# A change to a kernel

A Trainium2 kernel in Tile for eight cores. Each change is traced through the code before it is run; then its result is given, and at the end why.

## The inputs

From the reference program:

~~~python
D_MODEL = 1024
BATCH = 1
SEQ = 512
DEPTH = 1
HEAD_DIM = 64
SSD_HEADS = 16
SSD_D_INNER = SSD_HEADS * HEAD_DIM
SSD_GROUPS = 4
SSD_STATE = 128
SSD_CONV = 4
SSD_CHUNK = 128
CONV_CH = SSD_D_INNER + 2 * SSD_GROUPS * SSD_STATE
ATT_HEADS = 16
ATT_D = ATT_HEADS * HEAD_DIM
DILATED_PATTERNS = ((128, 1), (512, 4), (2048, 16))
MIX_WIDTH = SSD_D_INNER + ATT_D
IN_PROJ_WIDTH = SSD_D_INNER + CONV_CH + SSD_HEADS + 3 * ATT_D
D_FF = 4 * D_MODEL
N_MOD = 6
EPS = 1e-6
kernel_name = 'hybrid_ssd_dilated_attn_block'
_first_inputs = setup_float32
~~~

The reference program's inputs, by name, type and shape, before any split over the cores:

~~~text
x: bfloat16 [1, 512, 1024]
c: bfloat16 [1, 1024]
norm1_w: bfloat16 [1, 1024]
norm2_w: bfloat16 [1, 1024]
w_ada: bfloat16 [1, 1024, 6144]
b_ada: bfloat16 [1, 6144]
w_in: bfloat16 [1, 1024, 6160]
conv_w: bfloat16 [1, 4, 2048]
conv_b: bfloat16 [1, 2048]
dt_bias: bfloat16 [1, 16]
a_log: bfloat16 [1, 16]
d_skip: bfloat16 [1, 16]
ssd_norm_w: bfloat16 [1, 1024]
q_norm_w: bfloat16 [1, 64]
k_norm_w: bfloat16 [1, 64]
attn_norm_w: bfloat16 [1, 1024]
w_out: bfloat16 [1, 2048, 1024]
w_ff1: bfloat16 [1, 1024, 4096]
w_ff2: bfloat16 [1, 4096, 1024]
~~~

## The kernel

This version passes the check below.

~~~python
from concourse import mybir
import concourse.bass as bass
A = mybir.AluOpType
F = mybir.ActivationFunctionType
X = mybir.AxisListType.X
bf = mybir.dt.bfloat16
f32 = mybir.dt.float32
f16 = mybir.dt.float16
i32 = mybir.dt.int32
u16 = mybir.dt.uint16
RG = [list(range(8))]
EPS = 1e-6
NEG = -1.0e30
def input_shard_spec():
    eight = ("core_a", "core_b", "hbm")
    return {
        "ssd_norm_w": (None, eight),
        "attn_norm_w": (None, eight),
        "dt_bias": (None, eight),
        "a_log": (None, eight),
        "d_skip": (None, eight),
        "w_out": (None, None, "hbm"),
        "w_ff1": (None, None, eight),
        "w_ff2": (None, None, "hbm"),
    }
def kernel(tc, ins, outs):
    nc = tc.nc
    V, S, G, T = nc.vector, nc.scalar, nc.gpsimd, nc.tensor
    out = outs[0]
    from contextlib import ExitStack
    es = ExitStack()
    pool = es.enter_context(tc.sbuf_pool(name="sb", bufs=1))
    wk = es.enter_context(tc.sbuf_pool(name="wk", bufs=2))
    ps = es.enter_context(tc.psum_pool(name="ps", bufs=1))
    early = es.enter_context(ExitStack())
    early.enter_context(tc.manual_schedule(engines={mybir.EngineType.PE, mybir.EngineType.DVE, mybir.EngineType.Activation}))
    S.preload_act_table_set("natural_log_exp_and_others")
    def bank(tag, shape=(128, 512), dt=f32, name=None):
        nb = {"big": 3, "tok": 3, "sm": 2}[tag]
        return ps.tile(list(shape), dt, tag=tag, bufs=nb, name=name or tag)
    def after(inst, src):
        tc.add_manual_dep(
            inst.ins, src.ins.name,
            mybir.DependencyInfo(mybir.DependencyClass.Sync, mybir.DependencyReason.DATA),
            reason="hold the load",
        )
    D = nc.sync
    prm = pool.tile([10, 128], bf, name="prm")
    prc = pool.tile([8, 128], bf, name="prc")
    prn = pool.tile([31, 128], bf, name="prn")
    w_ada = ins["w_ada"][0]
    b_ada = ins["b_ada"][0]
    w_in = ins["w_in"][0]
    xin = pool.tile([128, 4, 1024], bf, name="xin", tag="r0")
    def load_x(tb):
        D.dma_start(out=xin[:, tb, :], in_=ins["x"][0, tb * 128 : tb * 128 + 128, :])
    D.dma_start(out=prc[:, :], in_=ins["c"][0].rearrange("(k p) -> k p", p=128))
    for tb in range(4):
        load_x(tb)
    D.dma_start(out=prm[0:8, :], in_=ins["norm1_w"][0].rearrange("(k p) -> k p", p=128))
    pid = D.partition_id()
    c128 = pid * 128
    grp = pid // 2
    wad = pool.tile([128, 8, 256], bf, name="wad", tag="r4")
    D.dma_start(out=wad[:], in_=w_ada[:, bass.ds(pid * 256, 256)].rearrange("(k p) n -> p k n", p=128))
    D.dma_start(out=prm[8:10, :], in_=b_ada[bass.ds(pid * 256, 256)].rearrange("(j n) -> j n", j=2))
    D.dma_start(out=prn[27:31, :], in_=b_ada[bass.ds(pid * 512 + 2048, 512)].rearrange("(j n) -> j n", j=4))
    wch = pool.tile([128, 3, 8, 128], bf, name="wch")
    def load_ch(j, off):
        return D.dma_start(out=wch[:, j, :, :], in_=w_in[:, bass.ds(off, 128)].rearrange("(k p) n -> p k n", p=128))
    wtok = pool.tile([128, 2, 8, 2, 128], bf, name="wtok")
    def load_tok(j, off):
        return D.dma_start(out=wtok[:, j // 2, :, j % 2, :], in_=w_in[:, bass.ds(c128 + off, 128)].rearrange("(k p) n -> p k n", p=128))
    load_tok(0, 3088)
    load_tok(1, 4112)
    cw = ins["conv_w"][0]
    cb_ = ins["conv_b"]
    D.dma_start(out=prn[0:4, :], in_=cw[:, bass.ds(c128, 128)])
    D.dma_start(out=prn[4:8, :], in_=cw[:, bass.ds(grp * 128 + 1024, 128)])
    D.dma_start(out=prn[8:12, :], in_=cw[:, bass.ds(grp * 128 + 1536, 128)])
    D.dma_start(out=prn[12:13, :], in_=cb_[:, bass.ds(c128, 128)])
    D.dma_start(out=prn[13:15, :], in_=cb_[0].rearrange("(s n) -> s n", s=4)[2:4, bass.ds(grp * 128, 128)])
    hpar = pool.tile([128, 3, 2], bf, name="hpar")
    pooled = []
    for o, n_ in ((17, "q_norm_w"), (18, "k_norm_w")):
        pooled.append(G.dma_start(out=prn[o : o + 1, :].rearrange("o (d n) -> o d n", d=2), in_=ins[n_][:, :].unsqueeze(1).to_broadcast([1, 2, 64])))
    pooled.append(G.dma_start(out=prn[15:16, :], in_=ins["ssd_norm_w"][:, :]))
    pooled.append(G.dma_start(out=prn[16:17, :], in_=ins["attn_norm_w"][:, :]))
    pooled.append(G.dma_start(out=prn[19:27, :], in_=ins["norm2_w"][0].rearrange("(k p) -> k p", p=128)))
    for o, n_ in enumerate(("dt_bias", "a_log", "d_skip")):
        pooled.append(G.dma_start(out=hpar[:, o, :], in_=ins[n_][:, :].partition_broadcast(128)))
    held = [load_ch(0, c128 + 1024), load_ch(1, grp * 128 + 2048), load_tok(2, 5136), load_ch(2, grp * 128 + 2560)]
    wdt = pool.tile([128, 8, 2], bf, name="wdt")
    held.append(D.dma_start(out=wdt[:], in_=w_in[:, bass.ds(pid * 2 + 3072, 2)].rearrange("(k p) n -> p k n", p=128)))
    held.append(load_tok(3, 0))
    wae = pool.tile([128, 8, 512], bf, name="wae", tag="r1")
    big = [held[-2], held[-1]]
    for q in range(2):
        big.append(D.dma_start(
            out=wae[:, q * 4 : q * 4 + 4, :],
            in_=w_ada[q * 512 : q * 512 + 512, bass.ds(pid * 512 + 2048, 512)].rearrange("(k p) n -> p k n", p=128),
        ))
    xown = pool.tile([128, 512], bf, name="xown")
    D.dma_start(out=xown[:], in_=ins["x"][0, bass.ds(grp * 128, 128), bass.ds((pid % 2) * 512, 512)])
    wo = [pool.tile([128, 8, 512], bf, name=f"wo{q}") for q in range(2)]
    wov = ins["w_out"][0].rearrange("(k p) n -> p k n", p=128)
    for q in (1, 0):
        for e in range(2):
            big.append(D.dma_start(out=wo[q][:, e * 4 : e * 4 + 4, :], in_=wov[:, q * 8 + e * 4 : q * 8 + e * 4 + 4, :]))
    w1 = pool.tile([128, 8, 512], bf, name="w1")
    w1v = ins["w_ff1"][0].rearrange("(k p) n -> p k n", p=128)
    for e in range(2):
        big.append(D.dma_start(out=w1[:, e * 4 : e * 4 + 4, :], in_=w1v[:, e * 4 : e * 4 + 4, :]))
    w2 = pool.tile([128, 8, 4, 512], bf, name="w2")
    w2v = ins["w_ff2"][0].rearrange("(r j p) n -> p r j n", p=128, j=4)
    for j in range(4):
        for e in range(2):
            big.append(D.dma_start(out=w2[:, e * 4 : e * 4 + 4, j, :], in_=w2v[:, e * 4 : e * 4 + 4, j, :]))
    for a_, b_ in zip(big, big[2:]):
        after(b_, a_)
    idf = pool.tile([128, 128], f32, name="idf")
    G.memset(idf[:], 1.0)
    G.affine_select(out=idf[:], in_=idf[:], pattern=[[-1, 128]], compare_op=A.is_equal, fill=0.0, base=0, channel_multiplier=1)
    idb = pool.tile([128, 128], bf, name="idb")
    V.tensor_copy(idb[:], idf[:])
    idh = pool.tile([128, 128], f16, name="idh")
    V.tensor_copy(idh[:], idf[:])
    eps = pool.tile([128, 1], f32, name="eps")
    V.memset(eps[:], EPS)
    tri = pool.tile([128, 128], f32, name="tri")
    G.memset(tri[:], 1.0)
    G.affine_select(out=tri[:], in_=tri[:], pattern=[[1, 128]], compare_op=A.is_ge, fill=0.0, base=0, channel_multiplier=-1)
    trineg = pool.tile([128, 128], bf, name="trineg")
    trib = pool.tile([128, 128], bf, name="trib")
    V.tensor_copy(trib[:], tri[:])
    V.tensor_scalar(trineg[:], tri[:], -NEG, NEG, op0=A.mult, op1=A.add)
    ssx = pool.tile([128, 4], f32, name="ssx")
    rsx = pool.tile([128, 4], f32, name="rsx")
    xh = pool.tile([128, 4, 1024], f16, name="xh", tag="r2")
    junk = pool.tile([128, 1024], bf, name="junk")
    junk2 = pool.tile([128, 1024], bf, name="junk2", tag="y")
    xT = [bank("tok" if i == 3 else "big", (128, 2, 512), f16, f"xT{i}") for i in range(4)]
    def warm(a_, b_, n_):
        pw = bank("tok", name="pw")
        for i in range(n_):
            T.matmul(pw[:, 0 : b_.shape[1]], a_, b_, start=True, stop=True)
    def x_square(tb):
        if tb != 1:
            S.activation(junk[:], xin[:, tb, :], F.Square, accum_out=ssx[:, tb : tb + 1])
        else:
            V.tensor_tensor_reduce(junk2[:], xin[:, tb, :], xin[:, tb, :], 1.0, 0.0, A.mult, A.add, ssx[:, tb : tb + 1])
    def x_stat(tb):
        S.activation(rsx[:, tb : tb + 1], ssx[:, tb : tb + 1], F.Ln, scale=1.0 / 1024.0, bias=eps[:])
        S.activation(rsx[:, tb : tb + 1], rsx[:, tb : tb + 1], F.Exp, scale=-0.5)
    def x_rest(tb):
        if tb != 2:
            x_stat(tb)
        if tb != 2:
            V.tensor_scalar(xh[:, tb, :], xin[:, tb, :], rsx[:, tb : tb + 1], None, op0=A.mult)
        for k in range(8):
            T.transpose(xT[k // 2][:, k % 2, tb * 128 : tb * 128 + 128], xh[:, tb, k * 128 : k * 128 + 128], idh[:])
    nstream = [0]
    def exchange(dst, src, **kw):
        nstream[0] += 1
        with tc.collective(replica_groups=RG, shared_outs=[dst], sems=1, stream=f"x{nstream[0]}") as cc:
            (recv,) = cc.sems
            inc = cc.remote_dma_broadcast_einops(dst, src, remote_sem=recv, **kw)
            cc.wait_inc(recv, inc, acquire=[dst])
    def allgather(dst, src):
        exchange(dst, src, repeat="R p f -> S p R f")
    def alltoall(dst, src):
        exchange(dst, src, rearrange="R p S f -> S p R f")
    pcp = bank("sm", (128, 64), bf, "pcp")
    T.transpose(pcp[:, 0:8], prc[:, :], idb[0:8, 0:8])
    pa_ = pool.tile([128, 18], f32, name="pa_")
    V.tensor_copy(pa_[:, 0:8], pcp[:, 0:8])
    ce = pool.tile([128, 8], f32, name="ce")
    S.activation(ce[:], pa_[:, 0:8], F.Exp, scale=-1.0)
    V.tensor_scalar(ce[:], ce[:], 1e30, 1.0, op0=A.min, op1=A.add)
    V.reciprocal(ce[:], ce[:])
    ca = pool.tile([128, 8], f16, name="ca")
    V.tensor_tensor(ca[:], ce[:], pa_[:, 0:8], op=A.mult)
    rel = pool.tile([128, 128], i32, name="rel")
    rel_i = G.iota(rel[:], pattern=[[-1, 128]], base=128, channel_multiplier=1)
    for d in pooled:
        after(d, rel_i)
    mi = pool.tile([128, 2, 128], i32, name="mi", tag="tm1")
    V.tensor_scalar(mi[:, 0, :], rel[:], 3, None, op0=A.bitwise_and)
    V.tensor_scalar(mi[:, 1, :], rel[:], 15, None, op0=A.bitwise_and)
    mf = pool.tile([128, 2, 128], f32, name="mf", tag="tm0")
    V.tensor_scalar(mf[:], mi[:], 0.0, None, op0=A.is_equal)
    warm(idb[:], idb[:], 28)
    x_square(0)
    x_square(1)
    x_rest(0)
    x_square(2)
    x_rest(1)
    x_stat(2)
    x_square(3)
    mp = bank("sm", (128, 2), f32, "mp")
    for j in range(2):
        for k in range(8):
            T.matmul(mp[:, j : j + 1], wad[:, k, j * 128 : j * 128 + 128], ca[:, k : k + 1], start=k == 0, stop=k == 7)
    V.tensor_scalar(xh[:, 2, :], xin[:, 2, :], rsx[:, 2:3], None, op0=A.mult)
    T.transpose(pcp[:, 32:42], prm[:, :], idb[0:10, 0:10])
    V.tensor_copy(pa_[:, 8:18], pcp[:, 32:42])
    mo = pool.tile([128, 2], f32, name="mo")
    mo_i = V.tensor_tensor(mo[:], mp[:], pa_[:, 16:18], op=A.add)
    x_rest(2)
    x_rest(3)
    warm(xh[:, 3, 0:128], xh[:, 3, 0:256], 11)
    for d in held:
        after(d, mo_i)
    ma = pool.tile([128, 8, 2], f32, name="ma")
    allgather(ma[:], mo[:])
    mav = ma[:].rearrange("p r j -> p (r j)")
    q0 = pool.tile([128, 512], f16, name="q0")
    q1 = pool.tile([128, 512], f16, name="q1")
    kT = pool.tile([128, 512], f16, name="kT")
    G.memset(q0[64:128, :], 0.0)
    G.memset(q1[0:64, :], 0.0)
    vaug = pool.tile([128, 4, 2, 65], bf, name="vaug")
    G.memset(vaug[:, :, :, 64:65], 1.0)
    u = pool.tile([128, 3, 515], bf, name="u", tag="r5")
    G.memset(u[:, :, 0:3], 0.0)
    pc = pool.tile([128, 31], f32, name="pc")
    diag = pool.tile([128, 12, 128], bf, name="diag", tag="r6")
    wqk = pool.tile([128, 1], f32, name="wqk")
    ncb = pool.tile([128, 3], f32, name="ncb")
    aneg = pool.tile([128, 2], f32, name="aneg")
    dtb = pool.tile([128, 2], f32, name="dtb")
    dsk = pool.tile([128, 2], f32, name="dsk")
    def par_diag(b):
        for i in range(b * 4, b * 4 + 4):
            V.tensor_scalar(diag[:, i, :], idb[:], pc[:, i : i + 1], None, op0=A.mult)
    def par():
        pcq = bank("sm", (128, 64), bf, "pcq")
        T.transpose(pcq[:, 0:31], prn[:, :], idb[0:31, 0:31])
        V.tensor_copy(pc[:], pcq[:, 0:31])
        V.scalar_tensor_tensor(wqk[:], pc[:, 17:18], -0.125, pc[:, 18:19], op0=A.mult, op1=A.mult)
        V.tensor_scalar(ncb[:], pc[:, 12:15], -1.0, None, op0=A.mult)
        S.activation(aneg[:], hpar[:, 1, :], F.Exp)
        V.tensor_scalar(aneg[:], aneg[:], -1.0, None, op0=A.mult)
        V.tensor_copy(dtb[:], hpar[:, 0, :])
        V.tensor_copy(dsk[:], hpar[:, 2, :])
    g1 = pool.tile([128, 8], f32, name="g1")
    V.scalar_tensor_tensor(g1[:], mav[:, 8:16], 1.0, pa_[:, 8:16], op0=A.add, op1=A.mult)
    h1 = pool.tile([128, 8, 512], f16, name="h1", tag="r3")
    for k in (0, 2, 6, 1, 3, 4, 7, 5):
        src = xT[k // 2][:, k % 2, :]
        if k in (2, 3, 7):
            S.activation(h1[:, k, :], src, F.Identity, bias=mav[:, k : k + 1], scale=g1[:, k : k + 1])
        else:
            V.tensor_scalar(h1[:, k, :], src, g1[:, k : k + 1], mav[:, k : k + 1], op0=A.mult, op1=A.add)
    act = pool.tile([128, 3, 512], bf, name="act")
    ses = {}
    def ch_proj(b):
        pu = bank("big", name="pu")
        for k in range(8):
            T.matmul(pu[:], wch[:, b, k, :], h1[:, k, :], start=k == 0, stop=k == 7)
        if b != 1:
            S.copy(u[:, b, 3:515], pu[:])
        else:
            V.tensor_copy(u[:, b, 3:515], pu[:])
    def ch_conv(b):
        pv = bank("big", name="pv")
        for i in range(4):
            T.matmul(pv[:], diag[:, b * 4 + i, :], u[:, b, i : i + 512], start=i == 0, stop=i == 3)
        se = wk.tile([128, 512], f32, name="se", tag="w2k", bufs=3)
        S.activation(se[:], pv[:], F.Exp, bias=ncb[:, b : b + 1], scale=-1.0)
        V.tensor_scalar(se[:], se[:], 1e18, None, op0=A.min)
        ses[b] = (pv, se)
    def ch_silu(b):
        pv, se = ses[b]
        S.activation(se[:], se[:], F.Ln, bias=1.0)
        S.activation(se[:], se[:], F.Exp, scale=-1.0)
        V.scalar_tensor_tensor(act[:, b, :], pv[:], pc[:, 12 + b : 13 + b], se[:], op0=A.add, op1=A.mult)
    relf = pool.tile([128, 128], f32, name="relf")
    V.tensor_copy(relf[:], rel[:])
    cnt = pool.tile([128, 3, 128], f32, name="cnt", tag="yo")
    V.tensor_tensor(cnt[:, 0, :], mf[:, 0, :], mf[:, 1, :], op=A.add)
    V.scalar_tensor_tensor(cnt[:, 1, :], relf[:], 128.0, cnt[:, 0, :], op0=A.is_le, op1=A.add)
    V.tensor_scalar(cnt[:, 2, :], cnt[:, 0, :], 1.0, None, op0=A.add)
    V.scalar_tensor_tensor(cnt[:, 2, :], relf[:], 128.0, cnt[:, 2, :], op0=A.is_ge, op1=A.mult)
    mask = pool.tile([128, 4, 128], f32, name="mask")
    lc = pool.tile([128, 3, 128], f32, name="lc", tag="hst")
    V.tensor_scalar(lc[:], cnt[:], 1.0, None, op0=A.max)
    S.activation(lc[:], lc[:], F.Ln)
    V.tensor_scalar(cnt[:], cnt[:], 0.0, -NEG, op0=A.is_equal, op1=A.mult)
    V.tensor_tensor(mask[:, 1:4, :], cnt[:], lc[:], op=A.subtract)
    V.tensor_copy(mask[:, 0, :], mask[:, 1, :])
    dts = pool.tile([128, 4, 2], f32, name="dts")
    dta = pool.tile([128, 4, 2], f32, name="dta")
    dtt = pool.tile([128, 4, 2], f32, name="dtt")
    dtp = pool.tile([128, 2, 4, 2], bf, name="dtp")
    nacs = pool.tile([128, 4, 2], f32, name="nacs")
    eacs = pool.tile([128, 4, 2], f32, name="eacs")
    last = pool.tile([128, 4, 2], f32, name="last")
    lm = pool.tile([128, 2, 512], f32, name="lm", tag="r4")
    dec = pool.tile([128, 4, 2], f32, name="dec")
    cdec = pool.tile([128, 4, 2], f32, name="cdec")
    def dt_proj():
        ptd = bank("sm", (128, 8), f32, "ptd")
        for tb in range(4):
            for k in range(8):
                T.matmul(ptd[:, tb * 2 : tb * 2 + 2], h1[:, k, tb * 128 : tb * 128 + 128], wdt[:, k, :], start=k == 0, stop=k == 7)
        V.tensor_tensor(dts[:], ptd[:].rearrange("p (t h) -> p t h", h=2), dtb[:].unsqueeze(1).to_broadcast([128, 4, 2]), op=A.add)
        V.tensor_scalar(dtt[:], dts[:], -1.0, None, op0=A.mult)
        V.tensor_tensor(dtt[:], dtt[:], dts[:], op=A.min)
        S.activation(dtt[:], dtt[:], F.Exp)
        S.activation(dtt[:], dtt[:], F.Ln, bias=1.0)
        V.scalar_tensor_tensor(dts[:], dts[:], 0.0, dtt[:], op0=A.max, op1=A.add)
        V.tensor_tensor(dta[:], dts[:], aneg[:].unsqueeze(1).to_broadcast([128, 4, 2]), op=A.mult)
        V.tensor_copy(dtp[:, 0], dta[:])
        V.tensor_tensor(dtp[:, 1], dta[:], dtp[:, 0], op=A.subtract)
    def decay():
        pac = bank("sm", (128, 8), f32, "pac")
        for e in range(2):
            T.matmul(pac[:], trib[:], dtp[:, e].rearrange("p t h -> p (t h)"), start=e == 0, stop=e == 1)
        prs = []
        for h in range(2):
            pr_ = bank("tok", (128, 4, 128), f32, "pr_")
            for c in range(4):
                for e in range(2):
                    T.matmul(pr_[:, c, :], dtp[:, e, c, h : h + 1].to_broadcast([128, 128]), trib[:], start=e == 0, stop=False)
                T.matmul(pr_[:, c, :], idb[:], trineg[:], start=False, stop=True)
            prs.append(pr_)
        V.tensor_scalar(nacs[:].rearrange("p t h -> p (t h)"), pac[:], -1.0, None, op0=A.mult)
        S.activation(eacs[:].rearrange("p t h -> p (t h)"), pac[:], F.Exp)
        for h in range(2):
            V.tensor_copy(last[:, :, h], prs[h][:, :, 127])
            for c in range(4):
                S.activation(lm[:, h, c * 128 : c * 128 + 128], prs[h][:, c, :], F.Exp, bias=nacs[:, c, h : h + 1])
        V.tensor_tensor(dec[:], last[:], nacs[:], op=A.add)
        S.activation(dec[:], dec[:], F.Exp)
        S.activation(cdec[:], last[:], F.Exp)
    zg = pool.tile([128, 4, 128], bf, name="zg")
    ze = pool.tile([128, 4, 128], f32, name="ze", tag="ze")
    zr = pool.tile([128, 4, 128], bf, name="zr")
    rq = pool.tile([128, 2, 8], f32, name="rq")
    qks = {}
    def tok_mm(pt, tb, w, k, first, last):
        T.matmul(pt[:, tb % 2, :], h1[:, k, tb * 128 : tb * 128 + 128], wtok[:, w, k].rearrange("p a b -> p (a b)"), start=first, stop=last)
    def qk_proj():
        pts = [bank("tok", (128, 2, 256), f32, "pt") for g in range(2)]
        ks = (0, 2, 6, 3, 1, 4, 7, 5)
        for e in range(2):
            for k in ks:
                for g in range(2):
                    tok_mm(pts[g], g * 2 + e, 0, k, k == ks[0], k == ks[-1])
        for g in range(2):
            ptv = pts[g][:].rearrange("p e n -> p (e n)")
            sq = wk.tile([128, 8, 64], f32, name="sq", tag="w2k", bufs=3)
            S.activation(sq[:].rearrange("p a b -> p (a b)"), ptv, F.Square, scale=0.125)
            V.tensor_reduce(rq[:, g, :], sq[:], axis=X, op=A.add)
            S.activation(rq[:, g, :], rq[:, g, :], F.Ln, bias=eps[:])
            S.activation(rq[:, g, :], rq[:, g, :], F.Exp, scale=-0.5)
            qk = wk.tile([128, 8, 64], f16, name="qk")
            V.tensor_tensor(
                qk[:], ptv.rearrange("p (a b) -> p a b", a=8),
                rq[:, g, :].unsqueeze(2).to_broadcast([128, 8, 64]), op=A.mult,
            )
            qks[g] = qk
    def qk_tr(g):
        sl = slice(g * 256, g * 256 + 256)
        qkf = qks[g][:].rearrange("p (e w a) b -> p e w (a b)", e=2, w=2)
        ptr = bank("sm", (128, 2, 256), f16, "ptr")
        for w in range(2):
            for e in range(2):
                T.transpose(ptr[:, w, e * 128 : e * 128 + 128], qkf[:, e, w, :], idh[:])
        V.tensor_scalar(kT[:, sl], ptr[:, 1, :], wqk[:], None, op0=A.mult)
        V.tensor_copy(q0[0:64, sl], ptr[0:64, 0, :])
        V.tensor_copy(q1[64:128, sl], ptr[64:128, 0, :])
    def vz_proj(g):
        pt = bank("tok", (128, 2, 256), f32, "pt")
        for tb in (2 * g, 2 * g + 1):
            for k in range(8):
                tok_mm(pt, tb, 1, k, k == 0, k == 7)
        V.tensor_copy(vaug[:, 2 * g : 2 * g + 2, :, 0:64], pt[:, :, 0:128].rearrange("p e (h d) -> p e h d", h=2))
        S.activation(ze[:, 2 * g : 2 * g + 2, :], pt[:, :, 128:256], F.Exp, scale=-1.0)
        S.copy(zr[:, 2 * g : 2 * g + 2, :], pt[:, :, 128:256])
    def z_silu():
        V.tensor_scalar(ze[:], ze[:], 1e18, None, op0=A.min)
        S.activation(ze[:], ze[:], F.Ln, bias=1.0)
        S.activation(ze[:], ze[:], F.Exp, scale=-1.0)
        G.tensor_tensor(zg[:], zr[:], ze[:], op=A.mult)
    ob = pool.tile([128, 4, 128], bf, name="ob")
    send_a = pool.tile([128, 8, 130], u16, name="send_a")
    ssa = pool.tile([128, 4], f32, name="ssa")
    nmx = pool.tile([128, 8], f32, name="nmx")
    rden = pool.tile([128, 4, 2], f32, name="rden")
    at = {}
    def att_a(i):
        qb, h = i // 2, i % 2
        W = (qb + 1) * 128
        sp = bank("tok", name="sp")
        T.matmul(sp[:, 0:W], (q0, q1)[h][:, qb * 128 : qb * 128 + 128], kT[:, 0:W], start=True, stop=True)
        sm = wk.tile([128, 512], f32, name="smk", tag="w2k", bufs=3)
        V.tensor_tensor_reduce(
            sm[:, 0:W], sp[:, 0:W], mask[:, 3 - qb :, :].rearrange("p a b -> p (a b)"),
            1.0, 3.0e38, A.add, A.min, nmx[:, i : i + 1],
        )
        pr = wk.tile([128, 512], bf, name="pr", bufs=3)
        S.activation(pr[:, 0:W], sm[:, 0:W], F.Exp, bias=nmx[:, i : i + 1], scale=-1.0)
        at[i] = pr
    def att_c(i):
        qb = i // 2
        pr = at[i]
        pT = bank("big", (128, 4, 128), bf, "pT")
        for kb in range(qb + 1):
            T.transpose(pT[:, kb, :], pr[:, kb * 128 : kb * 128 + 128], idb[:])
        pTs = wk.tile([128, 4, 128], bf, name="pTs", bufs=3)
        V.tensor_copy(pTs[:, 0 : qb + 1, :], pT[:, 0 : qb + 1, :])
        at[i] = pTs
    def att_d(i):
        qb, h = i // 2, i % 2
        if h == 0:
            at["po"] = bank("sm", (128, 2, 65), f32, "po")
        po = at["po"]
        for kb in range(qb + 1):
            T.matmul(po[:, h, :], at[i][:, kb, :], vaug[:, kb, h, :], start=kb == 0, stop=kb == qb)
        if h == 1:
            V.reciprocal(rden[:, qb, :], po[:, :, 64])
            V.tensor_tensor(
                ob[:, qb, :].rearrange("p (h d) -> p h d", h=2), po[:, :, 0:64],
                rden[:, qb, :].unsqueeze(2).to_broadcast([128, 2, 64]), op=A.mult,
            )
            S.activation(junk[:, 0:128], ob[:, qb, :], F.Square, accum_out=ssa[:, qb : qb + 1])
    def att_step(t):
        if t < 8:
            att_a(t)
        if 1 <= t < 9:
            att_c(t - 1)
        if 2 <= t:
            att_d(t - 2)
    def pack(send, tok, ss, wcol, name):
        for d in range(2):
            G.tensor_copy(send[:].rearrange("p (t d) f -> p t d f", d=2)[:, :, d, 128:130].bitcast(f32), ss[:].unsqueeze(2))
        yT = bank("big", (128, 4, 128), bf, name)
        for tb in range(4):
            T.transpose(yT[:, tb, :], tok[:, tb, :], idb[:])
        sv = send[:].rearrange("p (t d) f -> p t d f", d=2)
        V.tensor_scalar(sv[:, :, 0, 0:128].bitcast(bf), yT[:], wcol, None, op0=A.mult)
        S.activation(sv[:, :, 1, 0:128].bitcast(bf), yT[:], F.Copy, scale=wcol)
    recv_a = pool.tile([128, 8, 130], u16, name="recv_a")
    recv_s = pool.tile([128, 8, 130], u16, name="recv_s")
    xst = pool.tile([128, 4, 2, 64], bf, name="xst")
    xsb = pool.tile([128, 4, 2, 64], bf, name="xsb")
    xdt = pool.tile([128, 4, 2, 64], bf, name="xdt")
    xdd = pool.tile([128, 4, 2, 64], bf, name="xdd")
    Bt = pool.tile([128, 3, 128], bf, name="Bt")
    M = pool.tile([128, 2, 4, 128], bf, name="M", tag="M")
    hst = pool.tile([128, 3, 128], f32, name="hst", tag="hst")
    hsb = pool.tile([128, 3, 128], bf, name="hsb")
    y = pool.tile([128, 4, 2, 64], f32, name="y", tag="y")
    yo = pool.tile([128, 3, 2, 64], f32, name="yo", tag="yo")
    yb = pool.tile([128, 4, 128], bf, name="yb")
    sss = pool.tile([128, 4], f32, name="sss")
    send_s = pool.tile([128, 8, 130], u16, name="send_s")
    def ssd_x():
        pxs = bank("big", (128, 4, 128), bf, "pxs")
        for c in range(4):
            T.transpose(pxs[:, c, :], act[:, 0, c * 128 : c * 128 + 128], idb[:])
        V.tensor_copy(xsb[:], pxs[:].rearrange("p c (h d) -> p c h d", h=2))
        V.tensor_tensor(xdt[:], xsb[:], dts[:].unsqueeze(3).to_broadcast([128, 4, 2, 64]), op=A.mult)
        G.tensor_tensor(xdd[:, 0:3], xdt[:, 0:3], dec[:, 0:3].unsqueeze(3).to_broadcast([128, 3, 2, 64]), op=A.mult)
        for h in range(2):
            G.tensor_scalar(xst[:, :, h, :], xsb[:, :, h, :], dsk[:, h : h + 1], None, op0=A.mult)
    def ssd_b():
        pB = bank("big", (128, 3, 128), bf, "pB")
        for c in range(3):
            T.transpose(pB[:, c, :], act[:, 1, c * 128 : c * 128 + 128], idb[:])
        V.tensor_copy(Bt[:], pB[:])
    def ssd_m():
        pcb = bank("big", (128, 4, 128), f32, "pcb")
        for c in range(4):
            T.matmul(pcb[:, c, :], act[:, 1, c * 128 : c * 128 + 128], act[:, 2, c * 128 : c * 128 + 128], start=True, stop=True)
        for h in range(2):
            V.tensor_tensor(M[:, h], pcb[:], lm[:, h, :].rearrange("p (c l) -> p c l", c=4), op=A.mult)
    def ssd_h():
        pst = bank("big", (128, 3, 128), f32, "pst")
        for c in range(3):
            T.matmul(pst[:, c, :], Bt[:, c, :], xdd[:, c].rearrange("p h d -> p (h d)"), start=True, stop=True)
        V.tensor_copy(hst[:, 0, :], pst[:, 0, :])
        for c in (1, 2):
            for h in range(2):
                hs = slice(h * 64, h * 64 + 64)
                V.scalar_tensor_tensor(hst[:, c, hs], hst[:, c - 1, hs], cdec[:, c, h : h + 1], pst[:, c, hs], op0=A.mult, op1=A.add)
        G.tensor_copy(hsb[:], hst[:])
    pys = []
    def ssd_d():
        pyd = bank("big", (128, 4, 128), f32, "pyd")
        for c in range(4):
            T.matmul(pyd[:, c, :], idb[:], xst[:, c].rearrange("p h d -> p (h d)"), start=True, stop=False)
            for h in range(2):
                T.matmul(pyd[:, c, h * 64 : h * 64 + 64], M[:, h, c, :], xdt[:, c, h, :], start=False, stop=h == 1)
        pys.append(pyd)
    def ssd_o():
        pyo = bank("big", (128, 3, 128), f32, "pyo")
        for c in range(3):
            T.matmul(pyo[:, c, :], act[:, 2, (c + 1) * 128 : (c + 2) * 128], hsb[:, c, :], start=True, stop=True)
        V.tensor_tensor(yo[:], pyo[:].rearrange("p c (h d) -> p c h d", h=2), eacs[:, 1:4].unsqueeze(3).to_broadcast([128, 3, 2, 64]), op=A.mult)
        V.tensor_tensor(y[:, 1:4], pys[0][:, 1:4, :].rearrange("p c (h d) -> p c h d", h=2), yo[:], op=A.add)
    def ssd_y():
        V.tensor_tensor(yb[:, 0, :], pys[0][:, 0, :], zg[:, 0, :], op=A.mult)
        V.tensor_tensor(yb[:, 1:4, :], y[:, 1:4].rearrange("p c h d -> p c (h d)"), zg[:, 1:4, :], op=A.mult)
        for c in range(4):
            jk = junk[:, 128 * (c + 1) : 128 * (c + 2)]
            if c % 2:
                S.activation(jk, yb[:, c, :], F.Square, accum_out=sss[:, c : c + 1])
            else:
                V.tensor_tensor_reduce(jk, yb[:, c, :], yb[:, c, :], 1.0, 0.0, A.mult, A.add, sss[:, c : c + 1])
        pack(send_s, yb, sss, pc[:, 15:16], "yT")
        alltoall(recv_s[:], send_s[:])
    mb = pool.tile([128, 8, 4], f32, name="mb")
    mbv = mb[:].rearrange("p r j -> p (r j)")
    def mods():
        mp2 = bank("sm", (128, 4), f32, "mp2")
        for j in range(4):
            for k in range(8):
                T.matmul(mp2[:, j : j + 1], wae[:, k, j * 128 : j * 128 + 128], ca[:, k : k + 1], start=k == 0, stop=k == 7)
        mo2 = pool.tile([128, 4], f32, name="mo2")
        V.tensor_tensor(mo2[:], mp2[:], pc[:, 27:31], op=A.add)
        allgather(mb[:], mo2[:])
    qk_proj()
    par()
    early.close()
    for b in range(3):
        par_diag(b)
    qk_tr(0)
    ch_proj(0)
    qk_tr(1)
    att_step(0)
    dt_proj()
    ch_proj(1)
    ch_conv(0)
    att_step(1)
    decay()
    vz_proj(0)
    ch_silu(0)
    att_step(2)
    ch_proj(2)
    ssd_x()
    ch_conv(1)
    att_step(3)
    ch_silu(1)
    ch_conv(2)
    mods()
    att_step(4)
    vz_proj(1)
    ch_silu(2)
    ssd_b()
    att_step(5)
    ssd_m()
    ssd_h()
    att_step(6)
    z_silu()
    ssd_d()
    ssd_o()
    att_step(7)
    ssd_y()
    att_step(8)
    att_step(9)
    pack(send_a, ob, ssa, pc[:, 16:17], "oT")
    alltoall(recv_a[:], send_a[:])
    vpid = nc.vector.partition_id()
    half = vpid % 2
    g2a = pool.tile([128, 8], f32, name="g2a")
    V.scalar_tensor_tensor(g2a[:], mbv[:, 16:24], 1.0, pc[:, 19:27], op0=A.add, op1=A.mult)
    g2 = pool.tile([128, 4], f32, name="g2")
    V.tensor_copy(g2[:], g2a[:, bass.ds(half * 4, 4)])
    mh = pool.tile([128, 2, 4], f16, name="mh")
    V.tensor_copy(mh[:, 0, :], mbv[:, bass.ds(half * 4, 4)])
    V.tensor_copy(mh[:, 1, :], mbv[:, bass.ds(half * 4 + 24, 4)])
    sh2 = pool.tile([128, 8], f16, name="sh2")
    V.tensor_copy(sh2[:], mbv[:, 8:16])
    gbc = pool.tile([128, 2, 512], f32, name="gbc")
    for j in range(2):
        pg = bank("tok", (128, 4, 128), f32, "pg")
        for q in range(4):
            T.matmul(pg[:, q, :], mh[:, j, q : q + 1].to_broadcast([128, 128]), idh[:], start=True, stop=True)
        S.copy(gbc[:, j, :], pg[:].rearrange("p a b -> p (a b)"))
    late = es.enter_context(ExitStack())
    late.enter_context(tc.manual_schedule(engines={mybir.EngineType.PE, mybir.EngineType.DVE, mybir.EngineType.Activation}))
    def bcast(dst, vec, name):
        n_ = vec.shape[1]
        hl = pool.tile([128, 2, n_], bf, name=name)
        V.tensor_copy(hl[:, 0, :], vec)
        V.tensor_tensor(hl[:, 1, :], vec, hl[:, 0, :], op=A.subtract)
        for g in range(n_):
            for e in range(2):
                T.matmul(dst[:, g, :], hl[:, e, g : g + 1].to_broadcast([128, 128]), idb[:], start=e == 0, stop=e == 1)
    rs = pool.tile([128, 4], f32, name="rs")
    V.tensor_reduce(rs[:], recv_s[:, :, 128:130].bitcast(f32).rearrange("p (g d) o -> p g (d o)", d=2), axis=X, op=A.add)
    S.activation(rs[:], rs[:], F.Ln, scale=1.0 / 256.0, bias=eps[:])
    S.activation(rs[:], rs[:], F.Exp, scale=-0.5)
    warm(idb[:], mask[:, 1:3, :].rearrange("p a b -> p (a b)").bitcast(bf), 3)
    prb = bank("tok", (128, 4, 128), f32, "prb")
    bcast(prb, rs[:], "rsp")
    yn = pool.tile([128, 8, 128], bf, name="yn")
    pb = bank("big", name="pb")
    for g in range(4):
        V.tensor_tensor(yn[:, 2 * g : 2 * g + 2, :], recv_s[:, 2 * g : 2 * g + 2, 0:128].bitcast(bf), prb[:, g, :].unsqueeze(1).to_broadcast([128, 2, 128]), op=A.mult)
        for r in (2 * g, 2 * g + 1):
            T.matmul(pb[:], yn[:, r, :], wo[0][:, r, :], start=r == 0, stop=r == 7)
    ra = pool.tile([128, 1], f32, name="ra")
    V.tensor_reduce(ra[:], recv_a[:, :, 128:130].bitcast(f32).rearrange("p r o -> p (r o)"), axis=X, op=A.add)
    S.activation(ra[:], ra[:], F.Ln, scale=1.0 / 1024.0, bias=eps[:])
    S.activation(ra[:], ra[:], F.Exp, scale=-0.5)
    ga = pool.tile([128, 512], f32, name="ga", tag="M")
    V.tensor_scalar(ga[:], gbc[:, 0, :], ra[:], None, op0=A.mult)
    xn1 = pool.tile([128, 512], f32, name="xn1", tag="ze")
    V.tensor_tensor(xn1[:], pb[:], gbc[:, 0, :], op=A.mult)
    V.tensor_tensor(xn1[:], xn1[:], xown[:], op=A.add)
    pas = [bank("big", (128, 256), f32, f"pa{n}") for n in range(2)]
    for n in range(2):
        for r in range(8):
            T.matmul(pas[n][:], recv_a[:, r, 0:128].bitcast(bf), wo[1][:, r, n * 256 : n * 256 + 256], start=r == 0, stop=r == 7)
    xn = pool.tile([128, 512], f32, name="xn")
    xb = pool.tile([128, 512], bf, name="xb")
    xs2 = pool.tile([128, 2], f32, name="xs2")
    send_x = [pool.tile([128, 256 + 2 * n], u16, name=f"send_x{n}") for n in range(2)]
    recv_x = [pool.tile([128, 8, 256 + 2 * n], u16, name=f"recv_x{n}", tag=("r0", "r2")[n]) for n in range(2)]
    tms = [pool.tile([128, 256], f32, name=f"tm{n}", tag=f"tm{n}") for n in range(2)]
    for n in range(2):
        nsl = slice(n * 256, n * 256 + 256)
        V.tensor_tensor(tms[n][:], pas[n][:], ga[:, nsl], op=A.mult)
        V.tensor_tensor(xb[:, nsl], tms[n][:], xn1[:, nsl], op=A.add)
        px = bank("tok", (128, 2, 128), bf, "px")
        for q in range(2):
            T.transpose(px[:, q, :], xb[:, n * 256 + q * 128 : n * 256 + q * 128 + 128], idb[:])
        S.activation(junk[:, nsl], xb[:, nsl], F.Square, accum_out=xs2[:, n : n + 1])
        V.tensor_tensor(
            send_x[n][:, 0:256].bitcast(bf).rearrange("p (q t) -> p q t", q=2), px[:],
            g2[:, 2 * n : 2 * n + 2].unsqueeze(2).to_broadcast([128, 2, 128]), op=A.mult,
        )
        if n == 1:
            V.tensor_tensor(send_x[1][:, 256:258].bitcast(f32), xs2[:, 0:1], xs2[:, 1:2], op=A.add)
        allgather(recv_x[n][:], send_x[n][:])
    pbb = bank("tok", name="pbb")
    for k in range(8):
        T.matmul(pbb[:], sh2[:, k : k + 1].to_broadcast([128, 128]), w1[:, k, :], start=k == 0, stop=k == 7)
    bB = pool.tile([128, 512], f16, name="bB")
    S.copy(bB[:], pbb[:])
    for n in range(2):
        nsl = slice(n * 256, n * 256 + 256)
        G.tensor_tensor(xn[:, nsl], tms[n][:], xn1[:, nsl], op=A.add)
    xg = [recv_x[n][:, :, 0:256].bitcast(bf).rearrange("p (t d) (q c) -> p d q t c", d=2, q=2) for n in range(2)]
    recv_h = [pool.tile([128, 8, 128], bf, name=f"recv_h{j}", tag=f"r{3 + j}") for j in range(4)]
    send_h = [pool.tile([128, 4, 2, 128], bf, name=f"send_h{j}") for j in range(4)]
    def ff_bias(j):
        T.matmul(pfs[j][:], bB[:, j * 128 : j * 128 + 128], dgr[:].rearrange("p t c -> p (t c)"), start=False, stop=True)
    pfs = [bank("tok" if j == 3 else "big", name="pf") for j in range(4)]
    for n in range(2):
        if n == 1:
            r2 = pool.tile([128, 4], f32, name="rr2")
            V.tensor_reduce(r2[:], recv_x[1][:, :, 256:258].bitcast(f32).rearrange("p (t d) o -> p t (d o)", d=2), axis=X, op=A.add)
            S.activation(r2[:], r2[:], F.Ln, scale=1.0 / 1024.0, bias=eps[:])
            ri = pool.tile([128, 4], f32, name="ri")
            S.activation(ri[:], r2[:], F.Exp, scale=0.5)
            rsq = pool.tile([128, 4], f32, name="rsq")
            S.activation(rsq[:], r2[:], F.Exp, scale=-1.0)
            dgr = pool.tile([128, 4, 128], f16, name="dgr")
            for t in range(4):
                V.tensor_scalar(dgr[:, t, :], idh[:], ri[:, t : t + 1], None, op0=A.mult)
            rown = pool.tile([128, 1], f32, name="rown")
            V.tensor_copy(rown[:], rsq[:, bass.ds(vpid // 2, 1)])
            gr = pool.tile([128, 512], f32, name="gr", tag="y")
            V.tensor_scalar(gr[:], gbc[:, 1, :], rown[:], None, op0=A.mult)
        for j in range(4):
            for m, (d, q) in enumerate(((0, 0), (0, 1), (1, 0), (1, 1))):
                k = d * 4 + n * 2 + q
                T.matmul(pfs[j][:], w1[:, k, j * 128 : j * 128 + 128], xg[n][:, d, q], start=n == 0 and m == 0, stop=False)
            if n == 1:
                ff_bias(j)
    def ff_out(j):
        V.tensor_copy(send_h[j][:, :, 1, :], send_h[j][:, :, 0, :])
        alltoall(recv_h[j][:], send_h[j][:].rearrange("p t d c -> p (t d) c"))
    for j in range(4):
        rl = wk.tile([128, 512], f32, name="rl", tag="w2k", bufs=3)
        rlv = rl[:].rearrange("p (t c) -> p t c", t=4)
        if j % 2 == 0:
            S.activation(rl[:], pfs[j][:], F.Relu)
            V.tensor_tensor(send_h[j][:, :, 0, :], rlv, rlv, op=A.mult)
        else:
            V.tensor_scalar(rl[:], pfs[j][:], 0.0, None, op0=A.max)
            S.activation(send_h[j][:, :, 0, :], rlv, F.Square)
        ff_out(j)
    cols = ((0, 256), (256, 128), (384, 128))
    pz = [bank(("tok", "tok", "sm")[n], (128, w), f32, f"pz{n}") for n, (o, w) in enumerate(cols)]
    ov = out[0].rearrange("(t p) (h m c) -> p t h m c", p=128, h=2, m=2)
    allp = [pool.tile([128, 8, 256], bf, name=f"allp{m}", tag=("r1", "r0")[m]) for m in range(2)]
    first = []
    for n, (o, w) in enumerate(cols):
        for j in range(4):
            for r in range(8):
                T.matmul(pz[n][:], recv_h[j][:, r, :], w2[:, r, j, o : o + w], start=j == 0 and r == 0, stop=j == 3 and r == 7)
        t2 = wk.tile([128, w], f32, name="t2", tag=f"t2{w}")
        V.tensor_tensor(t2[:], pz[n][:], gr[:, o : o + w], op=A.mult)
        part = wk.tile([128, w], bf, name="part", tag=f"part{w}")
        p_i = V.tensor_tensor(part[:], t2[:], xn[:, o : o + w], op=A.add)
        m = o // 256
        allgather(allp[m][:, :, o % 256 : o % 256 + w], part[:])
        if n != 1:
            for h in range(2):
                eng = (nc.sync, nc.scalar)[h]
                d = eng.dma_start(out=ov[:, :, h, m, :], in_=allp[m][:].rearrange("p (t h) c -> p t h c", h=2)[:, :, h, :])
                if n == 0:
                    first.append(d)
    for d in first:
        after(d, p_i)
    es.close()
~~~

## The check

Each version is built for the chip and then run in the instruction-level simulator with its race detector on. The run must end, and the outputs must be finite and agree with the reference within bounds. A version can fail by a data race, a semaphore race, a deadlock, NaN or inf, wrong values, a read of memory that it has not written, or a refusal by the build. The simulator fills memory that was never written with NaN and refuses most reads of bytes that still belong to an earlier tile. Tile gives a tile its slot at its first write; tiles of one tag take their slots in the order in which the code first writes them, while other ready work may be reordered; a deadlock over slots is found when the kernel is built.

## Change 1, to the kernel above

~~~diff
--- before.py
+++ after.py
@@ -36,7 +36,9 @@
     early.enter_context(tc.manual_schedule(engines={mybir.EngineType.PE, mybir.EngineType.DVE, mybir.EngineType.Activation}))
     S.preload_act_table_set("natural_log_exp_and_others")
     def bank(tag, shape=(128, 512), dt=f32, name=None):
-        nb = {"big": 3, "tok": 3, "sm": 2}[tag]
+        name = name or tag
+        tag = "sm" if tag == "sm" else "b"
+        nb = {"b": 6, "sm": 2}[tag]
         return ps.tile(list(shape), dt, tag=tag, bufs=nb, name=name or tag)
     def after(inst, src):
         tc.add_manual_dep(
@@ -252,6 +254,8 @@
             S.activation(h1[:, k, :], src, F.Identity, bias=mav[:, k : k + 1], scale=g1[:, k : k + 1])
         else:
             V.tensor_scalar(h1[:, k, :], src, g1[:, k : k + 1], mav[:, k : k + 1], op0=A.mult, op1=A.add)
+    par_diag(1)
+    par_diag(2)
     act = pool.tile([128, 3, 512], bf, name="act")
     ses = {}
     def ch_proj(b):
@@ -275,6 +279,8 @@
         S.activation(se[:], se[:], F.Ln, bias=1.0)
         S.activation(se[:], se[:], F.Exp, scale=-1.0)
         V.scalar_tensor_tensor(act[:, b, :], pv[:], pc[:, 12 + b : 13 + b], se[:], op0=A.add, op1=A.mult)
+    par()
+    par_diag(0)
     relf = pool.tile([128, 128], f32, name="relf")
     V.tensor_copy(relf[:], rel[:])
     cnt = pool.tile([128, 3, 128], f32, name="cnt", tag="yo")
@@ -523,10 +529,7 @@
         V.tensor_tensor(mo2[:], mp2[:], pc[:, 27:31], op=A.add)
         allgather(mb[:], mo2[:])
     qk_proj()
-    par()
     early.close()
-    for b in range(3):
-        par_diag(b)
     qk_tr(0)
     ch_proj(0)
     qk_tr(1)
~~~

### Trace

1. Hunks in the diff's order.
   - `bank`: tags `big` (3 slots) and `tok` (3 slots) become one tag `b` with 6 slots; `sm` keeps 2. `name` is resolved before the tag is rewritten.
   - After the `h1` loop: new calls `par_diag(1)` and `par_diag(2)`, touching `diag[:, 4:12, :]` and `pc[:, 4:12]`.
   - After `ch_silu`'s definition: new calls `par()` and `par_diag(0)`, touching an `sm` bank (`pcq`), `prn`, `pc`, `wqk`, `ncb`, `aneg`, `dtb`, `dsk` and `diag[:, 0:4, :]`.
   - After `qk_proj()`: the old `par()` and the loop of `par_diag(b)` are removed.

2. PSUM total: 6 + 2 = 8 one-bank slots, the same eight banks as 3 + 3 + 2. Every former `big` or `tok` tile fits one 2 KiB bank; for example, `(128, 2, 512)` f16 is 2048 bytes. The lookup `{"b": 6, "sm": 2}[tag]` sees only `b` or `sm`, so no key is missing.

3. Could the merged ring deadlock in the manually scheduled opening?
   - First writes in `b`: the `pw` of `warm(idb[:], idb[:], 28)`, then `xT0` to `xT3` in `x_rest(0)`, then the second `pw`. That makes six slots.
   - `qk_proj` then asks for two `pt` tiles. The first takes the first `pw` slot, whose matmuls come earlier on PE. The second needs another release, and `xT0` is freed by the `h1` operations on k = 0 and 1, both issued before `qk_proj`.
   - Those operations wait on `mav`, hence on the allgather of `mo`, which needs none of these slots. No cycle.

4. Middle of the ring: `pv` lives from `ch_conv(b)` to `ch_silu(b)`.
   - For b = 0, the new `b` tiles between are `sp` of `att_a(1)`, `pT` of `att_c(0)`, two `pr_` and one `pt`. With `pv` that is six, and `sp` and `pT` have readers that need no later slot.
   - For b = 2, they are `sp` of `att_a(4)`, `pT` of `att_c(3)` and `pt` of `vz_proj(1)`: four with `pv`.
   - `pyd` is held from `ssd_d` to `ssd_y`; `pyo`, `sp` of `att_a(7)` and `pT` of `att_c(6)` come between. That also fits.

5. Late part: after the two `pg`, the order is `pw`, `prb`, `pb`, `pa0`, `pa1`, two `px`, `pbb`, four `pf`, then `pz0` and `pz1`. The four `pf` are live together, leaving two slots. `pz0` and `pz1` can take those or slots freed by the `rl` reads. No hold around a cycle appears.

6. Who writes `pc` before `par_diag(1)` reads it?
   - The call expands to `V.tensor_scalar(diag[:, i, :], idb[:], pc[:, i : i + 1], None, op0=A.mult)` for i = 4, 5, 6, 7; `par_diag(2)` covers i = 8 to 11.
   - `pc = pool.tile([128, 31], f32, name="pc")` only declares the tile.
   - The only write of `pc` in the kernel is `V.tensor_copy(pc[:], pcq[:, 0:31])`, inside `par()`.
   - `def par():` stands earlier but is only a definition. Its sole call is now after `ch_silu`, below both `par_diag` calls.

7. Could the dependency tracker or the scheduler put the write first? Dependencies follow the order in which the code issues instructions: a read with no earlier write gets no producer, and the later `tensor_copy` becomes a write after that read. In addition, `manual_schedule` names DVE and `early.close()` is still further down, so on DVE the eight `diag` multiplies precede the copy. The wrong order is therefore certain.

8. What does the read meet? `pc` has no tag of its own with an earlier tile in it, and a tile receives its slot only at its first write. At i = 4 the operand has neither slot nor data. If an address were given, the bytes would be unwritten NaN fill. Either way the first event is a read of unwritten memory.

9. Remaining places. `par_diag(0)` follows `par()`, so its `pc[:, 0:4]` is written. The `pcq` of `par()` is the third `sm` tile after `pcp` and `mp`; `pcp` is freed by the copies into `pa_`, earlier on DVE. The `T.transpose` of `prn` now precedes `qk_proj` on PE and waits only for parameter loads, the pooled ones held behind `rel_i`, which was issued long before. No cycle there.

10. Weighing: the merged pool closes at every place traced, and moving `par()` ahead of `qk_proj` is sound. Splitting the `par_diag` calls so that 1 and 2 precede `par()` makes eight reads of `pc` before its only write, on every schedule. The forecast is a failure by a read of never-written memory; a refusal at build over the unplaced tile is the less likely form.

Verdict before the run: it reads memory that it has not written, or goes out of bounds (chance of passing: 3 in 100).

### Result

The version read memory that it had not written, or went out of bounds.

~~~text
concourse.bass_interp.WorkerFailure: Worker process crashed during simulation: 1 (exit code 1), 2 (exit code 1), 3 (exit code 1), 4 (exit code 1), 6 (exit code 1), 7 (exit code 1), 8 (exit code 1)
Worker 1 raised RuntimeError: Attempt to read data for sbuf tensor pc_337 (id: 46) accessed memory that's uninitialized
(The other workers' errors are in this exception's `raised`, and on stderr.)
~~~

## Trying a fix

Step 6 found it: `pc_337` in the message is the `pc` tile, which `par_diag(1)` and `par_diag(2)` read before `par()` writes it. The repair must place both calls below `par()`. Putting them after `par_diag(0)` keeps `par()` early, as the change intended.

~~~diff
--- before.py
+++ after.py
@@ -255,6 +255,4 @@
         else:
             V.tensor_scalar(h1[:, k, :], src, g1[:, k : k + 1], mav[:, k : k + 1], op0=A.mult, op1=A.add)
-    par_diag(1)
-    par_diag(2)
     act = pool.tile([128, 3, 512], bf, name="act")
     ses = {}
@@ -282,4 +280,6 @@
     par()
     par_diag(0)
+    par_diag(1)
+    par_diag(2)
     relf = pool.tile([128, 128], f32, name="relf")
     V.tensor_copy(relf[:], rel[:])
~~~

All twelve `diag` multiplies now follow the copy into `pc` on DVE, and they still precede every `ch_conv`. The `pcq` tile finds an `sm` slot, since `pcp` and `mp` are read before it. What remains is the merged tag `b`: late in the kernel four `pf`, `pz0` and `pz1` need no more than its six slots. No cycle is apparent, so a pass is likely. Chance of passing: 90 in 100.

The patched version passed the check.

The run confirms that the `pc` read is cured and that the merged `b` ring closes; the patched version was not run on a chip. Nothing is over-ordered, and only the early place of two `par_diag` calls is given up. Calling `par()` directly after the `h1` loop, above both calls, would also put them below it; that form was not run. No run tested either hunk alone.

## Why change 1 failed

A read takes as its producer only a write issued earlier in the code, and a definition issues nothing. The rule comes from the code order and the message.

In the original kernel the loop `for b in range(3):` came after `par()`, which protected these calls. A chip would be harmed: the code never refills `diag[:, 4:12, :]`, so the convolutions of blocks 1 and 2 would use weights made from whatever lay in the bytes of `pc`. That is not run.

The trace in hindsight. The forecast was right, for the right cause. Steps 6 and 7 decided it.

Step 8 has a false phrase, "the operand has neither slot nor data". The message names a read of an sbuf tensor during simulation, so the build did place it; only the data was missing. The result thereby closes the open doubt about a build refusal in steps 8 and 10.

The counts hold on recounting: eight banks, six `b` tiles up to the second `pw`, six with `pv` for b = 0, four for b = 2, eight `diag` multiplies. The patched version keeps the merged `b` ring and the early `par()`, which bears out the conclusions of steps 3 to 5 and 9. No second fault showed.

To carry over. When calls to a helper are moved up past the call that fills the tile it reads, find the one executed write of that tile and compare its place with every moved reader; an earlier `def` or `pool.tile` writes nothing.
